# A change to a kernel

A Trainium2 kernel in raw Bass. Each change is traced through the code before it is run; then its result is given, and at the end why.

## The inputs

From the reference program:

~~~python
D_MODEL = 1024
BATCH = 1
SEQ = 128
DEPTH = 1
DEC_BATCH = 1
DEC_SEQ = 256
PAST_LEN = 128
GRID_W = 64
D_CONV = D_MODEL
D_RNN = D_MODEL
N_RNN_HEADS = 8
RNN_HEAD_DIM = D_RNN // N_RNN_HEADS
CONV_MIX_W = 3
CONV_MIX_LEFT = 1
RNN_CONV_W = 4
RNN_CONV_LEFT = 2
RG_C = 8.0
N_GROUPS = 4
EXPERTS_PER_GROUP = 8
N_EXPERTS = N_GROUPS * EXPERTS_PER_GROUP
TOP_K = 2
D_EXPERT = 512
EPS = 1e-6
D_IN = 3 * D_CONV + 2 * D_RNN + 2 * D_MODEL
IN_SPLITS = (D_CONV, 2 * D_CONV, 3 * D_CONV, 3 * D_CONV + D_RNN, 3 * D_CONV + 2 * D_RNN,
             3 * D_CONV + 2 * D_RNN + D_MODEL)
F32 = jnp.float32
kernel_name = 'hybrid_conv_rglru_hmoe_diffusion_step'
~~~

The reference program's inputs, by name, type and shape:

~~~text
x_prompt: float32 [1, 128, 1024]
x_sample: float32 [1, 256, 1024]
state_rnn: float32 [1, 1, 2, 1024]
c: float32 [1, 1024]
c_ctx: float32 [1024]
w_ada: float32 [1, 1024, 6144]
b_ada: float32 [1, 6144]
g_norm1: float32 [1, 1024]
g_norm2: float32 [1, 1024]
w_in: float32 [1, 1024, 7168]
conv_w: float32 [1, 3, 1024]
w_conv_out: float32 [1, 1024, 1024]
rnn_conv_w: float32 [1, 4, 1024]
rnn_conv_b: float32 [1, 1024]
w_gate_a: float32 [1, 2, 8, 128, 128]
b_gate_a: float32 [1, 2, 1024]
w_gate_x: float32 [1, 2, 8, 128, 128]
b_gate_x: float32 [1, 2, 1024]
lam: float32 [1, 2, 1024]
w_rnn_out: float32 [1, 1024, 1024]
w_o: float32 [1, 1024, 1024]
w_router_group: float32 [1, 1024, 4]
b_router_group: float32 [1, 4]
w_router_expert: float32 [1, 1024, 32]
b_router_expert: float32 [1, 32]
w1: float32 [1, 32, 1024, 512]
w3: float32 [1, 32, 1024, 512]
w2: float32 [1, 32, 512, 1024]
g_final: float32 [1024]
~~~

## The kernel

This version passes the check below. Parts that the changes do not touch are left out, as marked.

~~~python
from contextlib import ExitStack
import concourse.bass as bass
from concourse import mybir
F32 = mybir.dt.float32
F32R = mybir.dt.float32r
U32 = mybir.dt.uint32
I32 = mybir.dt.int32
ALU = mybir.AluOpType
ACT = mybir.ActivationFunctionType
AX_X = mybir.AxisListType.X
P = 128
EPS = 1e-6
RG_C = 8.0
GRID_W = 64
def layer_program(nc, x_prompt, x_sample, state_rnn, c, c_ctx, w_ada, b_ada, g_norm1, g_norm2, w_in,
# ... lines 16 to 18 left out
    D = w_o.shape[1]
    NP_TOK = x_prompt.shape[1]
    NS_TOK = x_sample.shape[1]
    T = NP_TOK + NS_TOK
    TT = T // P
    KD = D // P
    NG = w_router_group.shape[2]
    NE = w_router_expert.shape[2]
    EG = NE // NG
    FE = w1.shape[3]
    JF = FE // P
    assert NP_TOK == P and D == 1024 and FE == 512 and NS_TOK % GRID_W == 0
    CW = 512
# ... lines 32 to 34 left out
    LAP = 8
    SUBS = 3
    QUART = KD * CW // 4
    BANKS = 8
# ... lines 39 to 42 left out
    CG = 1 + NP_TOK + 1 + ROWS * (GRID_W + 1)
    CAP = 64
    OB = 4
    OC = (T - CAP) // OB
    OT = OB * OC
# ... lines 48 to 51 left out
    CVW, RCW, RCB, BGA, BGX, LAM, NPAR = 96, 120, 152, 160, 176, 192, 208
    NPA = 96
# ... lines 54 to 65 left out
    U_COL = {"b": 0, "c": D, "v": 2 * D, "xr": 3 * D, "g": 4 * D, "ma": 5 * D, "mb": 6 * D}
    stream, chunks = [], []
    def add_chunk(kind, half):
        chunks.append((kind, half))
        for m in range(CT):
            stream.append((kind, CT * half + m))
    def add_gates(b):
        for h in (2 * b, 2 * b + 1):
            for d in range(2):
# ... lines 75 to 82 stand in the diff
    START = [("par", 0), ("par", 1), ("adaR", 0), ("xT", 0), ("xT", 1), ("xT", 2), ("xT", 3), ("adaR", 1),
             ("adaC", 0), ("xT", 4), ("xT", 5), ("xT", 6), ("xT", 7), ("adaR", 2), ("adaC", 1),
             ("adaC", 2), ("adaR", 3), ("adaC", 3)]
    stream += START
# ... lines 87 to 110 left out
    N_OF = {s: n for n, s in enumerate(stream)}
# ... lines 112 to 117 left out
    with ExitStack() as ctx:
        def sb(name, shape, dt=F32):
            return ctx.enter_context(nc.sbuf_tensor(name, shape, dt))
        def sem(name):
            return ctx.enter_context(nc.semaphore(name))
        CHUNK = 4 * KD * CW
        HALF = P // 2
        assert CAP == HALF
        TROWS = 80
# ... lines 127 to 141 left out
        cp = over("cp", "cp", [P, 2 * 4 * CG])
        h_hl = over("h_hl", "ra", [P, 2, KD, T], F32R)
        mod_sb = over("mod_sb", "gw", [P, 3, 2, D])
        x_T = over("x_T", "ra", [P, KD, HALF])
# ... lines 146 to 154 left out
        slot6 = over("slot6", "lru", [P, KD * CW], offset=4 * KD * T)
        slot7 = over("slot7", "lru", [P, KD * CW], offset=4 * KD * T + CHUNK)
        row_junk = over("row_junk", "lru", [P, D], offset=4 * KD * T + 2 * CHUNK)
        assert 4 * KD * T + 2 * CHUNK + 4 * D <= sizes["lru"] + sizes["sub"]
        oh = sb("oh", [P, 2 * TT * 2 * NE + TT * NE + TT * 2 * 2 * CAP])
        pT = sb("pT", [P, NPAR])
        ident = sb("ident", [P, P])
        ones = sb("ones", [P, P])
        before = sb("before", [P, P])
# ... lines 164 to 169 stand in the diff
        A1 = sb("A1", [P, KD, 2])
        sp = sb("sp", [P, 6, 16])
        rate = sb("rate", [P, 2, 16])
        stc = sb("stc", [P, 16])
        stat = sb("stat", [P, 3, 3, TT])
# ... lines 175 to 178 left out
        rt = sb("rt", [P, TT, 64])
        rti = sb("rti", [P, TT, 16], U32)
        rank = sb("rank", [P, TT, 2])
# ... lines 182 to 187 left out
        weight_col = sb("weight_col", [CAP, 4])
        idx = [sb(f"idx{s}", [CAP, 1], U32) for s in range(2)]
# ... lines 190 to 192 left out
        bank = [ctx.enter_context(nc.psum_tensor(f"bank{i}", [P, 512], F32)) for i in range(BANKS)]
        x_in_rows = xcy[:, 0:TT * D].rearrange("p (t d) -> p t d", t=TT)
        oh_u = oh[:, :].bitcast(U32)
        n_oh = TT * 2 * NE
        pick = oh[:, 0:n_oh].rearrange("p (t k e) -> p t k e", t=TT, k=2)
        tok_oh = oh[:, n_oh:2 * n_oh].rearrange("p (t k e) -> p t k e", t=TT, k=2)
# ... lines 199 to 204 stand in the diff
        G1, A2, B2 = mod_sb[:, 0], mod_sb[:, 1], mod_sb[:, 2]
        x_rows = hg[:, :].rearrange("p (t d) -> p t d", t=TT)
        xc = xcy[:, :].rearrange("p (k t) -> p k t", k=KD)
# ... lines 208 to 213 left out
        xs = lru[:, 0:TT * D].rearrange("p (t d) -> p t d", t=TT)
        junk = lru[:, TT * D:TT * D + D]
        SA = lru[:, 0:KD * T].rearrange("p (k t) -> p k t", k=KD)
# ... lines 217 to 220 left out
        gfin = cp[:, 2 * D:3 * D]
# ... lines 222 to 232 left out
        h2 = xcy[:, 0:2 * D].rearrange("p (b d) -> p b d", b=2)
        x1T = xcy[:, 2 * D:3 * D].rearrange("p (k t) -> p k t", k=KD)
# ... lines 235 to 259 left out
        tile_done = sem("tile_done")
        bank_free = [sem(f"bank_free{s}") for s in range(BANKS)]
# ... lines 262 to 294 left out
        mod_out = sem("modulation_out")
        mod_in = [sem(f"modulation_in{v}") for v in range(4)]
        gfin_in = sem("g_final_in")
# ... lines 298 to 303 stand in the diff
        both_ready = sem("both_ready")
        wr_ready = sem("router_times_gain")
        places_ready = sem("places_ready")
        step_p = sem("gpsimd_step")
        onehots_ready = sem("onehots_ready")
# ... lines 309 to 315 left out
        idx_ready = sem("idx_ready")
        gathers_begun = sem("gathers_begun")
        xg_in = [sem(f"xg_in{s}") for s in range(2)]
        xg_used = sem("xg_transposed")
        xT_a = sem("x_blocks_by_scalar")
        xT_v = sem("x_blocks_by_vector")
# ... lines 322 to 362 left out
        def wait_tile(eng, name):
            eng.wait_ge(tile_done, N_OF[name] + 1)
        def wait_read(eng, name):
            n = N_OF[name]
            eng.wait_ge(bank_free[n % BANKS], n // BANKS + 1)
# ... lines 368 to 398 left out
                wait_tile(eng, ("wo", TT - 1, chunks[n][1]))
# ... lines 400 to 417 left out
        def wait_weights(eng, i, s, w):
            n = moe_slot(s, w)
            before_moe = N1 // SLOTS if n in IN_RING else 0
            eng.wait_ge(moe_landed[n], 16 * (i * (3 * LAP // MSLOTS) + (3 * s + w) // MSLOTS + 1 + before_moe))
        @block.sync
        def _(eng):
# ... lines 424 to 451 left out
            wait_tile(eng, ("yb", KD - 1))
            eng.wait_ge(mod_out, 16)
            def load_mod(v, dst):
                eng.dma_start(dst, mod_rows_v[:, v, :].partition_broadcast(P)).then_inc(mod_in[v], 16)
# ... lines 456 to 475 left out
            load(1, 1, 2)
            wait_chunk_used(eng, N1 - SLOTS + 3)
            load(2, 2, 0)
# ... lines 479 to 484 stand in the diff
                multiplied_in(e - 3)
                load(e, s, 0)
                multiplied_out(e - 3)
# ... lines 488 to 490 left out
            for s in range(3, LAP):
                load_expert(s, s)
            with eng.Fori(1, NE // LAP) as i:
                for s in range(LAP):
                    load_expert(i * LAP + s, s)
# ... lines 496 to 512 left out
        def _(eng):
            eng.memset(ident[:, :], 0.0).then_inc(consts, 1)
            eng.memset(ones[:, :], 1.0).then_inc(consts, 1)
# ... lines 516 to 518 left out
            eng.affine_select(out=before[:, :], in_=ones[:, :], compare_op=ALU.is_gt, fill=0.0,
                              base=0, pattern=[[1, P]], channel_multiplier=-1).then_inc(consts, 1)
            eng.iota(iota[:, :], pattern=[[1, T]], base=0, channel_multiplier=0,
                     allow_small_or_imprecise_dtypes=True).then_inc(consts, 1)
            eng.iota(tok[:, :, :], pattern=[[0, 2], [P, TT]], base=-UNUSED, channel_multiplier=1,
# ... lines 524 to 530 stand in the diff
                                       bounds_check=T - 1, oob_is_err=False).then_inc(xg_in[s], 16)
            def token_column(e, s):
                eng.tensor_copy(token_col[:, s:s + 1], slot_token[:, bass.ds(e, 1)]).then_inc(token_cols, 1)
# ... lines 534 to 536 left out
                write_lo(eng, q, lo_p)
            steps = [0]
            def then(ins):
# ... lines 540 to 578 stand in the diff
                    weight_column(i * 4 + s, s)
            eng.wait_ge(added, 6 * (NE - 1))
            for b in range(2, 4):
                eng.wait_ge(gated, 6 * (NE - 1) + b + 1)
                rows = x_rows[:, b // 2, (b % 2) * CW:(b % 2 + 1) * CW]
                eng.tensor_tensor(rows, rows, last_gated[:, b - 2, :], ALU.add).then_inc(added_last, 1)
            eng.wait_ge(flag_ready, 1)
            most = eng.value_load(flag[0:1, 0:1], min_val=0, max_val=T)
            with eng.If(most > CAP):
# ... lines 588 to 610 left out
        def _(eng):
            def open_tile(name):
                n = N_OF[name]
                if n >= BANKS:
                    eng.wait_ge(bank_free[n % BANKS], n // BANKS)
                return bank[n % BANKS]
            def transpose_params(j):
                rows = (NPA, NPAR - NPA)[j]
                ps = open_tile(("par", j))
                eng.wait_ge(params_in[j], 16 * (7 if j == 0 else 6))
                eng.transpose(ps[:, 0:rows], par_rows[0:rows, j, :], ident[0:rows, 0:rows])\
                    .then_inc(tile_done, 1)
            def transpose_x(k):
                ps = open_tile(("xT", k))
                eng.wait_ge(xs_ready, TT)
                for t in range(TT):
                    mm = eng.transpose(ps[:, t * P:(t + 1) * P], xs[:, t, k * P:(k + 1) * P], ident[:, :])
                mm.then_inc(tile_done, 1)
            def ada_rows(j):
# ... lines 630 to 633 left out
                for k in range(KD):
                    g = 32 * (k % 4)
                    mm = eng.matmul(ps[g:g + 32, :], cvec[:, k, :], slot_k(n)[:, k, :], start=(k < 4), stop=(k >= 4))
                mm.then_inc(tile_done, 1)
            def ada_columns(j):
                ps = open_tile(("adaC", j))
                rows = arow[:, j, :] if j < 4 else arow_late
                eng.wait_ge(selectors, 1)
                wait_read(eng, ("adaR", j))
                for m in range(CT):
                    mm = eng.matmul(ps[:, 2 * m:2 * m + 2], rows[:, m * P:(m + 1) * P], selc[:, :],
                                    start=True, stop=True)
                mm.then_inc(tile_done, 1)
            def transpose_mod():
# ... lines 648 to 651 left out
                eng.transpose(ps[0:2 * 4 * KD, 0:P], mod2[:, :, :, :].rearrange("p c v k -> p (c v k)"), ident[:, :])\
                    .then_inc(tile_done, 1)
            def router_constants():
# ... lines 655 to 658 left out
                for cnd in range(2):
                    for k in range(KD):
                        mm = eng.matmul(ps[:, 64 * cnd:64 * cnd + NG + NE], mod2[:, cnd, 1, k:k + 1].to_broadcast([P, P]),
                                        wr[:, k, :], start=(k == 0), stop=(k == KD - 1))
                mm.then_inc(tile_done, 1)
            def first_project(kind, x):
# ... lines 665 to 673 left out
                for m in range(SUBS):
                    wait_split(eng, m)
                    for k in range(KD):
                        mm = eng.matmul(tiles[m][:, 0:T], pairs[m][:, 1, k, :], x[:, 0, k, :],
# ... lines 678 to 680 left out
            def project(kind, half, x, ms=range(CT), ready=None):
                for m in ms:
                    ps = open_tile((kind, CT * half + m))
                    q = quarter_of(kind, CT * half + m)
                    _, pair = quarter(q)
                    wait_split(eng, q)
                    for k in range(KD):
# ... lines 688 to 691 left out
                        mm = eng.matmul(ps[:, 0:T], pair[:, 0, k, :], x[:, 0, k, :],
                                        start=False, stop=(k == KD - 1))
                    mm.then_inc(tile_done, 1)
            def gates(b):
                for h in (2 * b, 2 * b + 1):
                    eng.wait_ge(xc_ready, h + 1)
                    for d in range(2):
                        for x in range(2):
                            ps = open_tile(("gate", h, d, x))
                            eng.matmul(ps[:, 0:TG], gw[:, x, d, h, :], xc[:, h, :],
                                       start=True, stop=True).then_inc(tile_done, 1)
# ... lines 703 to 730 left out
            eng.transpose(ps[0:16, 0:P], stc[:, :], ident[:, :]).then_inc(tile_done, 1)
            def out_rows(t, half, between=()):
                ps = open_tile(("wo", t, half))
                n = C_OF[("wo", half)]
                wait_chunk(eng, n)
                for k in range(KD):
                    if t == 0 and half == 0:
                        eng.wait_ge(merged_ready, k + 1)
                    if k == KD // 2:
                        for name in between:
                            tile_work[name[0]](*name[1:])
                    mm = eng.matmul(ps[:, :], SA[:, k, t * P:(t + 1) * P], slot_k(n)[:, k, :],
                                    start=(k == 0), stop=(k == KD - 1))
                mm.then_inc(tile_done, 1)
            def transpose_x1(t, half):
                ps = open_tile(("x1T", t, half))
                eng.wait_ge(x1_ready, 2 * t + half + 1)
                for m in range(4):
                    k = 4 * half + m
                    mm = eng.transpose(ps[:, m * P:(m + 1) * P], x_rows[:, t, k * P:(k + 1) * P], ident[:, :])
                mm.then_inc(tile_done, 1)
            def route(t):
                ps = open_tile(("route", t))
                eng.wait_ge(wr_ready, 2)
                for k in range(KD):
                    if k % 4 == 0:
                        wait_read(eng, ("x1T", t, k // 4))
# ... lines 758 to 763 stand in the diff
                for u in range(t):
                    eng.matmul(ps[:, 0:NE], ones[:, :], both[:, u, :], start=(u == 0), stop=False)
                eng.matmul(ps[:, 0:NE], before[:, :], both[:, t, :], start=(t == 0), stop=True)\
                    .then_inc(tile_done, 1)
            def count_tokens():
                ps = open_tile(("count",))
                for t in range(TT):
# ... lines 771 to 796 stand in the diff
                for k in range(KD):
                    b, m = k // 4, k % 4
                    mm = eng.transpose(bank[b][:, m * P:m * P + TROWS], rows[0:TROWS, k, :], ident[0:TROWS, 0:TROWS])
                mm.then_inc(xg_used, 1)
            def sum_weights():
                eng.wait_ge(weights_ready, TT)
                for t in range(TT):
                    for k in range(2):
                        mm = eng.matmul(bank[7][0:CAP, 0:NE], rank_oh[:, t, k, 0, :], pick[:, t, k, :],
                                        start=(t == 0 and k == 0), stop=(t == TT - 1 and k == 1))
                mm.then_inc(weights_done, 1)
            def spread(i, s, e, bs):
                eng.wait_ge(y_lo_done, e + 1)
                eng.wait_ge(onehot_ready, e + 1)
                for b in bs:
# ... lines 812 to 814 left out
                    elif b == 2:
                        eng.wait_ge(slot_weights, 1)
                    eng.matmul(bank[SPREAD[b % 3]][:, :], token_oh[s % 2][:, t * P:(t + 1) * P], y_hl[:, half, :],
# ... lines 818 to 825 stand in the diff
                w1_k, w3_k = (moe_slots[moe_slot(s, w)].rearrange("p (k n) -> p k n", k=KD) for w in range(2))
                ps = bank[2]
                for k in range(KD):
                    if k == 3:
                        between()
                    eng.matmul(ps[HALF:P, :], x_T[:, k, :], w1_k[:, k, :], start=(k == 0), stop=(k == KD - 1))
                    mm = eng.matmul(ps[0:HALF, :], x_T[:, k, :], w3_k[:, k, :], start=(k == 0), stop=(k == KD - 1))
                mm.then_inc(h13_done, 1)
            def z_times(i, s, e, first):
                eng.wait_ge(zT_in, e + 1)
                if not first:
# ... lines 837 to 839 left out
                ps = bank[4]
                for j in range(JF):
                    eng.matmul(ps[0:HALF, :], zT_buf[:, j * HALF:(j + 1) * HALF], w[:, j, 0:CW],
                               start=(j == 0), stop=(j == JF - 1))
                    mm = eng.matmul(ps[HALF:P, :], zT_buf[:, j * HALF:(j + 1) * HALF], w[:, j, CW:D],
                                    start=(j == 0), stop=(j == JF - 1))
                mm.then_inc(y_done, 1)
            def transpose_z(e):
                eng.wait_ge(z_ready, e + 1)
                rows = z_rows.rearrange("t (j p) -> t j p", j=JF)
                for j in range(JF):
                    mm = eng.transpose(bank[6][:, j * P:j * P + TROWS], rows[0:TROWS, j, :], ident[0:TROWS, 0:TROWS])
                mm.then_inc(zT_done, 1)
            def expert(i, s, last=False):
                e = i * LAP + s
                first = isinstance(i, int) and i == 0 and s == 0
                def spread_before(bs):
                    if not first:
# ... lines 858 to 872 stand in the diff
                for s in range(LAP):
                    expert(i, s)
            for s in range(LAP):
                expert(NE // LAP - 1, s, last=(s == LAP - 1))
            spread(NE // LAP - 1, LAP - 1, NE - 1, range(6))
            eng.wait_ge(flag_ready, 1)
            most = eng.value_load(flag[0:1, 0:1], min_val=0, max_val=T)
            with eng.If(most > CAP):
                eng.wait_ge(added, 6 * NE - 2)
                eng.wait_ge(added_last, 2)
                for b in range(OB):
                    for t in range(TT):
                        for k in range(2):
                            eng.wait_ge(o_onehot, (b * TT + t) * 2 + k + 1)
                            mm = eng.matmul(bank[0][0:OC, b * NE:(b + 1) * NE],
                                            orank[:, b * OC:(b + 1) * OC], tok_oh[:, t, k, :],
                                            start=(t == 0 and k == 0), stop=(t == TT - 1 and k == 1))
                            mm.then_inc(o_table, 1)
                eng.wait_ge(o_list, 1)
                with eng.Fori(0, NE) as e:
                    eng.wait_ge(o_xg_in, e * (16 * OB) + 16 * OB)
                    for b in range(OB):
                        rows = oxg[0:OC, b, :].rearrange("t (p k) -> t k p", k=KD)
                        eng.wait_ge(o_xgT, e * (2 * OB) + 2 * b + 1)
                        for k in range(KD):
                            mm = eng.transpose(bank[k // 4][:, (k % 4) * OC:(k % 4 + 1) * OC],
                                               rows[:, k, :], ident[0:OC, 0:OC])
                        mm.then_inc(o_trans, 1)
# ... lines 901 to 903 left out
                    for j in range(JF):
                        eng.wait_ge(o_z, e * JF + j + 1)
                        for m in range(2):
                            w = ring[:, m, :].rearrange("p (k n) -> p k n", k=KD)
                            for k in range(KD):
                                mm = eng.matmul(bank[2 + m][:, 0:OT], w[:, k, j * P:(j + 1) * P],
                                                oxgT[:, k, :], start=(k == 0), stop=(k == KD - 1))
                            mm.then_inc(o_prod, 1)
# ... lines 912 to 914 left out
                    for b in range(OB):
                        eng.wait_ge(o_y, e * (2 * OB) + 2 * b + 1)
                        for half in range(2):
                            for j in range(JF):
                                mm = eng.matmul(bank[4 + half][0:OC, :], oz[:, j, b * OC:(b + 1) * OC],
                                                w[:, j, half * 512:(half + 1) * 512],
                                                start=(j == 0), stop=(j == JF - 1))
                        mm.then_inc(o_down, 1)
        @block.scalar
        def _(eng):
            steps = [0]
            def then(ins):
                ins.then_inc(step_a, 1)
                steps[0] += 1
                eng.wait_ge(step_a, steps[0])
            def tile(name):
                n = N_OF[name]
                eng.wait_ge(tile_done, n + 1)
                return bank[n % BANKS], bank_free[n % BANKS]
            fed = [0]
            def feed(last_q):
                while fed[0] <= min(last_q, NQ - 1):
# ... lines 937 to 941 left out
                    eng.activation(pair[:, 0], src, ACT.Copy).then_inc(hi_ready, 1)
# ... lines 943 to 1095 left out
            for kind, dst in (("ma", SA), ("mb", SB)):
                for k in range(KD):
# ... lines 1098 to 1102 left out
                    if kind == "mb":
                        eng.wait_ge(hg_ready, KD)
                        eng.activation(hs_hl[:, 0, k, :], hs[:, k, :], ACT.Copy).then_inc(act_hi, 1)
# ... lines 1106 to 1108 left out
            for k in range(KD):
                feed_behind("yb", k)
                if k == CT - 1:
                    ps, free = tile(("modT",))
                    eng.activation(mod_rows, ps[0:2 * 4 * KD, 0:P], ACT.Copy).then_inc(free, 1)
                    wait_read(eng, ("modT",))
                    eng.dma_start(mod_dram[:, :], mod_rows).then_inc(mod_out, 16)
                if k == 2:
                    for kk in range(KD):
                        wait_read(eng, ("b", kk))
                        eng.activation(h_hl[:, 0, kk, :], ya_in[:, kk, :], ACT.Copy).then_inc(act_hi, 1)
# ... lines 1120 to 1126 stand in the diff
            eng.dma_start(state_new[0, 0].rearrange("d (k p) -> (d k) p", p=P), st_sb)\
                .then_inc(state_out, 16)
            def x1_copy(t, half):
                ps, free = tile(("x1T", t, half))
                if half == 0 and t >= 1:
                    wait_tile(eng, ("route", t - 1))
                eng.activation(x1T[:, 4 * half:4 * half + 4, :].rearrange("p k t -> p (k t)"),
                               ps[:, :], ACT.Copy).then_inc(free, 1)
            def square(t):
                eng.wait_ge(x1_ready, 2 * t + 2)
                eng.activation(row_junk[:, :], x_rows[:, t, :], ACT.Square, accum_out=stat[:, 1, 0, t:t + 1])\
# ... lines 1138 to 1142 left out
            def store(t):
                eng.wait_ge(h2_ready, t + 1)
                eng.dma_start(h2_dram[t * P:(t + 1) * P, :], h2[:, t % 2, :]).then_inc(h2_out[t], 16)
            def top_exps(t):
                eng.wait_ge(tops_ready, t + 1)
                eng.activation(rt[:, t, 0:NG], lg[:, t, 0:NG], ACT.Exp, bias=rt[:, t, 32:33],
                               accum_out=rt[:, t, 33:34])
                eng.activation(rt[:, t, 34:35], rt[:, t, 35:36], ACT.Exp).then_inc(texp_ready, 1)
# ... lines 1151 to 1153 left out
            x1_copy(0, 1)
            square(1)
            root(1)
# ... lines 1157 to 1172 stand in the diff
                eng.wait_ge(zT_done, e + 1)
                eng.activation(zT_buf[:, :].rearrange("p (j t) -> p j t", j=JF),
                               bank[6][:, :].rearrange("p (j t) -> p j t", j=JF)[:, :, 0:HALF], ACT.Copy)\
                    .then_inc(zT_in, 1)
            def y_hi(i, s, e):
# ... lines 1178 to 1180 left out
                for half in range(2):
                    rows = slice(half * HALF, (half + 1) * HALF)
                    eng.activation(y_hl[rows, half, :], bank[4][rows, :], ACT.Copy).then_inc(y_hi_done, 1)
            def expert(i, s, last=False):
                e = i * LAP + s
                eng.wait_ge(h13_done, e + 1)
                if not (isinstance(i, int) and i == 0 and s == 0):
                    eng.wait_ge(z_ready, e)
                eng.activation(sil, bank[2][HALF:P, :], ACT.Silu).then_inc(silu_done, 1)
                if not last:
# ... lines 1191 to 1197 stand in the diff
                for s in range(LAP):
                    expert(i, s)
            for s in range(LAP):
                expert(NE // LAP - 1, s, last=(s == LAP - 1))
            eng.wait_ge(flag_ready, 1)
            most = eng.value_load(flag[0:1, 0:1], min_val=0, max_val=T)
            with eng.If(most > CAP):
                with eng.Fori(0, NE) as e:
                    for b in range(OB):
                        eng.wait_ge(o_trans, e * OB + b + 1)
                        eng.activation(oxgT[:, 0:4, b * OC:(b + 1) * OC],
                                       bank[0][:, 0:4 * OC].rearrange("p (k t) -> p k t", k=4),
                                       ACT.Copy).then_inc(o_xgT, 1)
                    for j in range(JF):
                        eng.wait_ge(o_prod, e * (2 * JF) + 2 * j + 1)
                        eng.wait_ge(o_z, e * JF + j + 1)
                        eng.activation(osil, bank[2][:, 0:OT], ACT.Silu).then_inc(o_silu, 1)
                    for b in range(OB):
                        eng.wait_ge(o_down, e * OB + b + 1)
                        eng.activation(oy[0:OC, 0:512], bank[4][0:OC, :], ACT.Copy).then_inc(o_y, 1)
# ... lines 1218 to 1237 left out
        def _(eng):
            steps = [0]
            def then(ins):
                ins.then_inc(step_v, 1)
                steps[0] += 1
                eng.wait_ge(step_v, steps[0])
            def tile(name):
                n = N_OF[name]
                eng.wait_ge(tile_done, n + 1)
                return bank[n % BANKS], bank_free[n % BANKS]
            eng.memset(cvec[:, :, :], 0.0).then_inc(cvec_zero, 1)
# ... lines 1249 to 1255 left out
            def mean_square(norm, sl):
                eng.tensor_scalar(stat[:, norm, 1, sl], stat[:, norm, 0, sl], 1.0 / D, EPS,
                                  ALU.mult, ALU.add).then_inc(mean_ready, 1)
# ... lines 1259 to 1271 left out
            def ada_columns(j):
                ps, free = tile(("adaC", j))
                bias = pT[:, BADA + CT * j:BADA + CT * (j + 1)]
                for cnd in range(2):
# ... lines 1276 to 1279 left out
                    last = eng.tensor_tensor(
# ... lines 1281 to 1458 left out
            def router_constants():
                ps, free = tile(("rc",))
                eng.wait_ge(bias_in, 32)
                for cnd in range(2):
                    last = eng.tensor_tensor(rc[:, cnd, :], ps[:, 64 * cnd:64 * cnd + NG + NE], br[:, :], ALU.add)
                last.then_inc(free, 1)
# ... lines 1465 to 1467 left out
                ps, free = tile(("yb", k))
# ... lines 1469 to 1473 left out
            for k in range(KD):
# ... lines 1475 to 1478 left out
                wait_read(eng, ("yb", k))
                eng.tensor_tensor(SA[:, k, :], SA[:, k, :], SB[:, k, :], ALU.add).then_inc(merged_ready, 1)
            def residual(t, half):
                cnd = 0 if t == 0 else 1
                cols = slice(half * CW, (half + 1) * CW)
                ps, free = tile(("wo", t, half))
                if half or t:
                    eng.wait_ge(x1_ready, 2 * t + half)
                eng.tensor_tensor(wo_tmp, ps[:, :], G1[:, cnd, cols], ALU.mult).then_inc(free, 1)
                eng.wait_ge(free, N_OF[("wo", t, half)] // BANKS + 1)
                eng.tensor_tensor(x_rows[:, t, cols], x_rows[:, t, cols], wo_tmp, ALU.add).then_inc(x1_ready, 1)
            def mean(t):
                eng.wait_ge(ssq_ready, TT + t + 1)
                mean_square(1, slice(t, t + 1))
            def over_root(t):
                eng.wait_ge(rms_ready, t + 2)
# ... lines 1495 to 1506 stand in the diff
                ps, free = tile(("route", t))
                wait_read(eng, ("rc",))
                eng.scalar_tensor_tensor(out=lg[:, t, 0:NG], in0=ps[:, 0:NG], scalar=stat[:, 1, 0, t:t + 1],
                                         in1=rc[:, cnd, 0:NG], op0=ALU.mult, op1=ALU.add)
                eng.scalar_tensor_tensor(out=le[:, t, :], in0=ps[:, NG:NG + NE], scalar=stat[:, 1, 0, t:t + 1],
                                         in1=rc[:, cnd, NG:], op0=ALU.mult, op1=ALU.add).then_inc(free, 1)
                wait_read(eng, ("route", t))
# ... lines 1514 to 1523 left out
                for k in range(2):
                    last = eng.tensor_scalar(pick[:, t, k, :], iota[:, 0:NE], r[:, 46 + k:47 + k], None,
# ... lines 1526 to 1532 left out
            def weights(t):
                r = rt[:, t, :]
                eng.wait_ge(texp_ready, t + 1)
                then(eng.tensor_scalar(r[:, 48:49], r[:, 34:35], 1.0, None, ALU.add))
                then(eng.tensor_tensor(r[:, 49:50], r[:, 48:49], r[:, 33:34], ALU.mult))
                then(eng.reciprocal(wts[:, t, 0:1], r[:, 49:50]))
                then(eng.tensor_tensor(wts[:, t, 1:2], wts[:, t, 0:1], r[:, 34:35], ALU.mult))
                for k in range(2):
                    last = eng.tensor_scalar(pick[:, t, k, :], pick[:, t, k, :], wts[:, t, k:k + 1], None, ALU.mult)
# ... lines 1542 to 1557 stand in the diff
            eng.wait_ge(x_again, 32)
            eng.wait_ge(consts, 6)
            residual(0, 0)
# ... lines 1561 to 1575 stand in the diff
            mean(2)
            over_root(2)
            choose(2)
            norm2(2)
            place(2)
            ps, free = tile(("count",))
# ... lines 1582 to 1592 stand in the diff
                eng.wait_ge(token_cols, e + 1)
                if not (isinstance(e, int) and e < 2):
                    eng.wait_ge(spread_done, e * 6 - 6)
                eng.tensor_scalar(token_oh[s % 2][:, :], iota[:, :], token_col[:, s % 4:s % 4 + 1], None, ALU.is_equal)\
                    .then_inc(onehot_ready, 1)
            def y_lo(e):
                for half in range(2):
                    rows, others = (slice(h * HALF, (h + 1) * HALF) for h in (half, 1 - half))
                    eng.wait_ge(y_hi_done, e * 2 + half + 1)
                    last = eng.tensor_tensor(y_hl[others, half, :], bank[4][rows, :], y_hl[rows, half, :].bitcast(F32),
                                             ALU.subtract)
                last.then_inc(y_lo_done, 1)
            def add_spread(i, s, e, bs):
                def gate(b):
# ... lines 1607 to 1610 left out
                    eng.tensor_tensor(y_gated[:, b % 3, :], bank[SPREAD[b % 3]][:, :],
                                      G2[:, 0 if t == 0 else 1, half * CW:(half + 1) * CW], ALU.mult).then_inc(gated, 1)
                def add(b):
# ... lines 1614 to 1617 left out
                    rows = x_rows[:, t, half * CW:(half + 1) * CW]
                    eng.tensor_tensor(rows, rows, y_gated[:, b % 3, :], ALU.add).then_inc(added, 1)
# ... lines 1620 to 1623 left out
            def expert(i, s, last=False):
                e = i * LAP + s
                first = isinstance(i, int) and i == 0 and s == 0
# ... lines 1627 to 1630 left out
                if not first:
                    eng.wait_ge(zT_done, e)
                eng.scalar_tensor_tensor(out=z, in0=bank[2][0:HALF, :].rearrange("t (p j) -> t p j", j=JF),
# ... lines 1634 to 1636 left out
                if not last:
                    rows_copy(e + 1)
                if not first:
                    add_spread(i if s else i - 1, (s - 1) % LAP, e - 1, range(3, 6))
                token_onehot(e, s)
                y_lo(e)
            rows_copy(0)
            for t in range(TT):
                weights(t)
            eng.wait_ge(weights_done, 1)
            eng.tensor_copy(slot_weight[:, :], bank[7][0:CAP, 0:NE]).then_inc(slot_weights, 1)
            eng.wait_ge(mod_in[3], 16)
            for s in range(LAP):
                expert(0, s)
            with eng.Fori(1, NE // LAP - 1) as i:
                for s in range(LAP):
                    expert(i, s)
            for s in range(LAP):
                expert(NE // LAP - 1, s, last=(s == LAP - 1))
            def gate_last(b):
# ... lines 1657 to 1661 left out
                eng.tensor_tensor(dst, bank[SPREAD[b % 3]][:, :],
                                  G2[:, 0 if t == 0 else 1, half * CW:(half + 1) * CW], ALU.mult).then_inc(gated, 1)
            def add_last(b):
# ... lines 1665 to 1668 left out
                rows = x_rows[:, t, half * CW:(half + 1) * CW]
                eng.tensor_tensor(rows, rows, part, ALU.add).then_inc(added, 1)
# ... lines 1671 to 1680 left out
            eng.wait_ge(gfin_in, 16)
            def add_experts(t, w, done, then):
# ... lines 1683 to 1686 left out
                eng.tensor_tensor(x_rows[:, t, :], x_rows[:, t, :], y0, ALU.add).then_inc(done, 1)
            eng.wait_ge(flag_ready, 1)
            most = eng.value_load(flag[0:1, 0:1], min_val=0, max_val=T)
            with eng.If(most > CAP):
# ... lines 1691 to 1702 left out
                eng.tensor_scalar(olist_f, bank[0][0:OC, 0:OB * NE], float(UNUSED), None, ALU.add).then_inc(o_list, 1)
# ... lines 1704 to 1708 left out
                with eng.Fori(0, NE) as e:
# ... lines 1710 to 1714 left out
                    for j in range(JF):
                        eng.wait_ge(o_silu, e * JF + j + 1)
                        eng.wait_ge(o_prod, e * (2 * JF) + 2 * j + 2)
                        eng.tensor_tensor(oz[:, j, :], bank[3][:, 0:OT], osil, ALU.mult).then_inc(o_z, 1)
# ... lines 1719 to 1777 left out
~~~

## The check

Each version is built for the chip and then run in the instruction-level simulator with its race detector on. The run must end, and the outputs must be finite and agree with the reference within bounds. A version can fail by a data race, a semaphore race, a deadlock, NaN or inf, wrong values, a read of memory that it has not written, or a refusal by the build. The simulator fills memory that was never written with NaN and refuses most reads of bytes that still belong to an earlier tile.

## Change 1, to the kernel above

~~~diff
--- before.py
+++ after.py
@@ -75,8 +75,8 @@
                 for x in range(2):
                     stream.append(("gate", h, d, x))
     WO_ON = [("wo", 0, 0), ("wo", 0, 1), ("x1T", 0, 0), ("x1T", 0, 1), ("wo", 1, 0), ("route", 0), ("wo", 1, 1),
-             ("wo", 2, 0), ("x1T", 1, 0), ("x1T", 1, 1), ("rank", 0), ("route", 1), ("x1T", 2, 0), ("wo", 2, 1),
-             ("rank", 1), ("x1T", 2, 1), ("route", 2), ("rank", 2), ("count",), ("list",)]
+             ("rank", 0), ("x1T", 1, 0), ("x1T", 1, 1), ("wo", 2, 0), ("route", 1), ("x1T", 2, 0), ("wo", 2, 1),
+             ("rank", 1), ("x1T", 2, 1), ("route", 2), ("rank", 2), ("count",), ("x0",), ("list",)]
     assert TT == 3
     W_IN = [("xr", 0), 0, ("xr", 1), ("c", 0), 1, ("v", 0), ("b", 0), 2, ("g", 0), ("c", 1), 3, ("v", 1),
             ("b", 1), ("g", 1), ("ma", 0), ("ma", 1), ("mb", 0), ("mb", 1)]
@@ -164,6 +164,7 @@
         iota = sb("iota", [P, T])
         tok = sb("tok", [P, 2, TT])
         cvec = sb("cvec", [P, KD, 32])
+        assert TT * CAP <= 32 * KD
         selc = sb("selc", [P, 2])
         mod = sb("mod", [P, 2 * KD, 2])
         mod2 = sb("mod2", [P, 2, 4, KD])
@@ -199,6 +200,8 @@
         both = oh[:, 2 * n_oh:2 * n_oh + TT * NE].rearrange("p (t e) -> p t e", t=TT)
         rank_oh = oh[:, 2 * n_oh + TT * NE:2 * n_oh + TT * NE + TT * 2 * 2 * CAP]\
             .rearrange("p (t k c r) -> p t k c r", t=TT, k=2, c=2)
+        sel = cvec[:, :, :].rearrange("p k n -> p (k n)")[:, 0:TT * CAP].rearrange("p (t c) -> p t c", t=TT)
+        x1_gained = cp[:, 2 * D:3 * D]
         rc = pT[:, 0:2 * (NG + NE)].rearrange("p (c e) -> p c e", c=2)
         xTr = hg[:, :].rearrange("p (k t) -> p k t", k=KD)
         gw = gate_w[:, :].rearrange("p (x d h j) -> p x d h j", x=2, d=2, h=KD)
@@ -298,6 +301,9 @@
         state_out = sem("state_out")
         x1_ready = sem("x1_ready")
         h2_ready = sem("h2_ready")
+        x1_gain = sem("x1_times_gain")
+        sel_ready = sem("first_expert_onehots")
+        x0_used = sem("first_rows_used")
         h2_out = [sem(f"h2_out{t}") for t in range(TT)]
         tops_ready = sem("tops_ready")
         texp_ready = sem("top_exps_ready")
@@ -479,6 +485,7 @@
             eng.wait_ge(h2_ready, TT)
             load(2, 2, 1)
             load_mod(3, G2)
+            eng.dma_start(gfin, g_final.partition_broadcast(P)).then_inc(gfin_in, 16)
             multiplied_in(0)
             load(2, 2, 2)
             def load_expert(e, s):
@@ -524,7 +531,7 @@
                      allow_small_or_imprecise_dtypes=True).then_inc(consts, 1)
             def gather(e, s):
                 eng.tensor_copy(idx[s][:, :], lists[:, bass.ds(e, 1)]).then_inc(idx_ready, 1)
-                eng.wait_ge(idx_ready, e + 1)
+                eng.wait_ge(idx_ready, e)
                 eng.sem_inc(gathers_begun, 1)
                 eng.indirect_dma_start(out=xg[0:CAP, s, :], out_offset=None, in_=h2_dram[:, :],
                                        in_offset=bass.IndirectOffsetOnAxis(ap=idx[s][:, 0:1], axis=0),
@@ -540,39 +547,49 @@
                 ins.then_inc(step_p, 1)
                 steps[0] += 1
                 eng.wait_ge(step_p, steps[0])
-            def places(t):
-                r = rt[:, t, :]
+            def times_gain(t, half):
+                cols = slice(half * CW, (half + 1) * CW)
+                eng.wait_ge(x1_ready, 2 * t + half + 1)
+                if t:
+                    eng.wait_ge(h2_ready, t)
+                eng.tensor_tensor(x1_gained[:, cols], x_rows[:, t, cols], A2[:, 0 if t == 0 else 1, cols],
+                                  ALU.mult).then_inc(x1_gain, 1)
+            def token_rows(t):
                 eng.wait_ge(both_ready, t + 1)
-                then(eng.tensor_scalar(r[:, 52:54], r[:, 46:48], float(NE // 2), 2.0, ALU.is_lt, ALU.mult))
-                eng.tensor_scalar(r[:, 50:52], r[:, 46:48], float(NE // 2), float(CAP - 1), ALU.is_ge, ALU.mult)
-                then(eng.tensor_scalar(r[:, 52:54], r[:, 52:54], -1.0, None, ALU.add))
-                for k in range(2):
-                    eng.tensor_scalar(rank_oh[:, t, k, :, :], iota[:, 0:CAP].unsqueeze(1).to_broadcast([P, 2, CAP]),
-                                      r[:, 52 + k:53 + k], r[:, 50 + k:51 + k], ALU.mult, ALU.add)
                 for k in range(2):
                     last = eng.tensor_scalar(tok_oh[:, t, k, :], pick[:, t, k, :], tok[:, k, t:t + 1], None,
                                              ALU.mult)
                 last.then_inc(places_ready, 1)
-            for t in range(TT):
-                places(t)
+            wait_read(eng, ("yb", KD - 1))
+            eng.wait_ge(mod_in[2], 16)
+            times_gain(0, 0)
+            times_gain(0, 1)
+            times_gain(1, 0)
+            token_rows(0)
+            times_gain(1, 1)
+            times_gain(2, 0)
+            token_rows(1)
+            times_gain(2, 1)
+            token_rows(2)
             wait_read(eng, ("list",))
             eng.wait_ge(flag_ready, 1)
             for t in range(TT):
                 eng.wait_ge(h2_out[t], 16)
-            for e in range(2):
-                gather(e, e)
-                token_column(e, e)
+            token_column(0, 0)
+            gather(1, 1)
+            token_column(1, 1)
             eng.wait_ge(slot_weights, 1)
             for e in range(2):
                 weight_column(e, e)
             for e in range(2, 4):
-                eng.wait_ge(xg_used, e - 1)
+                if e >= 3:
+                    eng.wait_ge(xg_used, e - 2)
                 gather(e, e % 2)
                 token_column(e, e)
                 weight_column(e, e)
             with eng.Fori(1, NE // 4) as i:
                 for s in range(4):
-                    eng.wait_ge(xg_used, i * 4 + (s - 1))
+                    eng.wait_ge(xg_used, i * 4 + (s - 2))
                     gather(i * 4 + s, s % 2)
                     eng.wait_ge(z_ready, i * 4 + (s - 3))
                     token_column(i * 4 + s, s)
@@ -758,6 +775,18 @@
                     mm = eng.matmul(ps[:, 0:NG + NE], x1T[:, k, :], wr_gain[:, 0 if t == 0 else 1, k, :],
                                     start=(k == 0), stop=(k == KD - 1))
                 mm.then_inc(tile_done, 1)
+            def first_rows(t, ks=range(KD)):
+                ps = bank[N_OF[("x0",)] % BANKS]
+                if t == 0 and ks[0] == 0:
+                    open_tile(("x0",))
+                rows = h2[:, t % 2, :].rearrange("t (p k) -> t k p", k=KD)
+                eng.wait_ge(sel_ready, t + 1)
+                eng.wait_ge(h2_ready, t + 1)
+                for k in ks:
+                    mm = eng.matmul(ps[:, k * HALF:(k + 1) * HALF], rows[:, k, :], sel[:, t, :],
+                                    start=(t == 0 and k == 0), stop=(t == TT - 1 and k == KD - 1))
+                if ks[-1] == KD - 1:
+                    mm.then_inc(tile_done if t == TT - 1 else x0_used, 1)
             def rank_tokens(t):
                 ps = open_tile(("rank", t))
                 eng.wait_ge(both_ready, t + 1)
@@ -771,26 +800,45 @@
                     mm = eng.matmul(ps[:, 0:NE], ones[:, :], both[:, t, :], start=(t == 0),
                                     stop=(t == TT - 1))
                 mm.then_inc(tile_done, 1)
-            def list_tokens():
-                ps = open_tile(("list",))
-                eng.wait_ge(onehots_ready, TT)
-                for t in range(TT):
+            def list_tokens(ts):
+                ps = bank[N_OF[("list",)] % BANKS]
+                if ts[0] == 0:
+                    open_tile(("list",))
+                eng.wait_ge(onehots_ready, ts[-1] + 1)
+                eng.wait_ge(places_ready, ts[-1] + 1)
+                for t in ts:
                     for k in range(2):
                         mm = eng.matmul(ps[:, 0:NE], rank_oh[:, t, k, :, :].rearrange("p c r -> p (c r)"), tok_oh[:, t, k, :],
                                         start=(t == 0 and k == 0), stop=(t == TT - 1 and k == 1))
-                mm.then_inc(tile_done, 1)
-            tile_work = {"wo": out_rows, "x1T": transpose_x1, "route": route, "rank": rank_tokens,
-                         "count": count_tokens, "list": list_tokens}
-            between = {("wo", 1, 0): [("x1T", 0, 0), ("x1T", 0, 1)], ("wo", 2, 1): [("x1T", 2, 0)]}
-            inside = [name for names in between.values() for name in names]
-            for name in WO_ON:
-                if name in between:
-                    out_rows(*name[1:], between[name])
-                elif name not in inside:
-                    tile_work[name[0]](*name[1:])
-            for b in range(BANKS):
-                uses = (len(stream) - b + BANKS - 1) // BANKS
-                eng.wait_ge(bank_free[b], uses)
+                if ts[-1] == TT - 1:
+                    mm.then_inc(tile_done, 1)
+            def out_with_transposes(t, half, *blocks):
+                out_rows(t, half, [("x1T", *b) for b in blocks])
+            tile_work = {"x1T": transpose_x1}
+            out_rows(0, 0)
+            out_rows(0, 1)
+            out_with_transposes(1, 0, (0, 0), (0, 1))
+            route(0)
+            out_rows(1, 1)
+            rank_tokens(0)
+            out_with_transposes(2, 0, (1, 0), (1, 1))
+            route(1)
+            out_with_transposes(2, 1, (2, 0))
+            rank_tokens(1)
+            first_rows(0, range(0, 4))
+            transpose_x1(2, 1)
+            route(2)
+            first_rows(0, range(4, KD))
+            first_rows(1)
+            list_tokens(range(0, 2))
+            rank_tokens(2)
+            count_tokens()
+            first_rows(2)
+            list_tokens(range(2, 3))
+            def banks_read(which):
+                for b in which:
+                    uses = (len(stream) - b + BANKS - 1) // BANKS
+                    eng.wait_ge(bank_free[b], uses)
             def transpose_rows(e, s, land):
                 eng.wait_ge(xg_in[s], land)
                 rows = xg[:, s, :].rearrange("t (p k) -> t k p", k=KD)
@@ -818,8 +866,8 @@
                                start=True, stop=True).then_inc(spread_done, 1)
             def hidden(i, s, e, first, between):
                 eng.wait_ge(xT_a, e + 1)
-                eng.wait_ge(xT_v, e + 1)
                 if not first:
+                    eng.wait_ge(xT_v, e)
                     eng.wait_ge(z_ready, e)
                 wait_weights(eng, i, s, 0)
                 wait_weights(eng, i, s, 1)
@@ -858,15 +906,14 @@
                         spread(i if s else i - 1, (s - 1) % LAP, e - 1, bs)
                 hidden(i, s, e, first, lambda: spread_before(range(3)))
                 if first:
+                    banks_read(range(BANKS))
                     sum_weights()
                 if not last:
-                    transpose_rows(e + 1, 1 - s % 2, 16 * (i * (LAP // 2) + (s + 1) // 2 + 1))
+                    transpose_rows(e + 1, 1 - s % 2, 16 * (i * (LAP // 2) + (s + 1) // 2 + (1 - s % 2)))
                 spread_before(range(3, 6))
                 transpose_z(e)
                 z_times(i, s, e, first)
-            for _ in range(4):
-                eng.matmul(bank[7][:, 0:T], ones[:, :], iota[:, :], start=True, stop=True)
-            transpose_rows(0, 0, 16)
+            banks_read((2, N_OF[("x0",)] % BANKS))
             for s in range(LAP):
                 expert(0, s)
             with eng.Fori(1, NE // LAP - 1) as i:
@@ -1120,7 +1167,6 @@
             follow("ya", 0)
             follow("ya", 1)
             wait_tile(eng, ("yb", KD - 1))
-            eng.dma_start(gfin, g_final.partition_broadcast(P)).then_inc(gfin_in, 16)
             ps, free = tile(("state",))
             eng.activation(st_sb, ps[0:16, 0:P], ACT.Copy).then_inc(free, 1)
             wait_read(eng, ("state",))
@@ -1157,16 +1203,18 @@
             store(0)
             x1_copy(1, 0)
             x1_copy(1, 1)
+            store(1)
             x1_copy(2, 0)
             square(2)
             x1_copy(2, 1)
             root(2)
-            store(1)
             store(2)
+            ps, _ = tile(("x0",))
+            eng.activation(x_T[:, 0:4, :].rearrange("p k t -> p (k t)"), ps[:, 0:4 * HALF], ACT.Copy).then_inc(xT_a, 1)
             for t in range(TT):
                 top_exps(t)
             def rows_copy(e):
-                eng.wait_ge(xg_used, e + 1)
+                eng.wait_ge(xg_used, e)
                 eng.activation(x_T[:, 0:4, :], bank[0][:, :].rearrange("p (m t) -> p m t", m=4)[:, :, 0:HALF], ACT.Copy)\
                     .then_inc(xT_a, 1)
             def zT_copy(e):
@@ -1191,7 +1239,6 @@
                     rows_copy(e + 1)
                 zT_copy(e)
                 y_hi(i, s, e)
-            rows_copy(0)
             for s in range(LAP):
                 expert(0, s)
             with eng.Fori(1, NE // LAP - 1) as i:
@@ -1495,12 +1542,13 @@
                 then(eng.reciprocal(stat[:, 1, 0, t:t + 1], stat[:, 1, 2, t:t + 1]))
             def norm2(t):
                 cnd = 0 if t == 0 else 1
+                eng.wait_ge(x1_gain, 2 * t + 2)
                 if t >= 2:
                     eng.wait_ge(h2_out[t - 2], 16)
-                then(eng.scalar_tensor_tensor(out=h2[:, t % 2, :], in0=x_rows[:, t, :],
-                                              scalar=stat[:, 1, 0, t:t + 1], in1=A2[:, cnd, :],
-                                              op0=ALU.mult, op1=ALU.mult))
-                eng.tensor_tensor(h2[:, t % 2, :], h2[:, t % 2, :], B2[:, cnd, :], ALU.add).then_inc(h2_ready, 1)
+                    eng.wait_ge(x0_used, t - 1)
+                eng.scalar_tensor_tensor(out=h2[:, t % 2, :], in0=x1_gained,
+                                         scalar=stat[:, 1, 0, t:t + 1], in1=B2[:, cnd, :],
+                                         op0=ALU.mult, op1=ALU.add).then_inc(h2_ready, 1)
             def choose(t):
                 r, u = rt[:, t, :], rti[:, t, :]
                 cnd = 0 if t == 0 else 1
@@ -1542,16 +1590,18 @@
                 last.then_inc(weights_ready, 1)
             def place(t):
                 ps, free = tile(("rank", t))
-                eng.wait_ge(x1_ready, min(2 * t + 5, 2 * TT))
+                then(eng.tensor_copy(rt[:, t, 55:56], ps[:, 0:1]))
+                eng.tensor_scalar(sel[:, t, :], iota[:, 0:CAP], rt[:, t, 55:56], both[:, t, 0:1],
+                                  ALU.is_equal, ALU.mult).then_inc(sel_ready, 1)
+                eng.wait_ge(x1_ready, 4 if t == 0 else 2 * TT)
                 for k in range(2):
                     ins = eng.tensor_tensor(rank_m[:, k, :], ps[:, 0:NE], pick[:, t, k, :], ALU.mult)
                 ins.then_inc(free, 1)
                 wait_read(eng, ("rank", t))
                 then(eng.reduce_sum(rank[:, t, :], rank_m[:, :, :], AX_X))
-                eng.wait_ge(places_ready, t + 1)
                 for k in range(2):
-                    last = eng.tensor_scalar(rank_oh[:, t, k, :, :], rank_oh[:, t, k, :, :], rank[:, t, k:k + 1],
-                                             None, ALU.is_equal)
+                    last = eng.tensor_scalar(rank_oh[:, t, k, :, :], iota[:, 0:CAP].unsqueeze(1).to_broadcast([P, 2, CAP]),
+                                             rank[:, t, k:k + 1], None, ALU.is_equal)
                 last.then_inc(onehots_ready, 1)
             for v in range(3):
                 eng.wait_ge(mod_in[v], 16)
@@ -1561,15 +1611,15 @@
             residual(0, 1)
             mean(0)
             over_root(0)
+            residual(1, 0)
             norm2(0)
-            residual(1, 0)
             choose(0)
             residual(1, 1)
             mean(1)
             over_root(1)
+            place(0)
+            norm2(1)
             residual(2, 0)
-            norm2(1)
-            place(0)
             choose(1)
             residual(2, 1)
             place(1)
@@ -1582,11 +1632,13 @@
             eng.reduce_max(cmax[:, :], ps[:, 0:NE], AX_X).then_inc(free, 1)
             wait_read(eng, ("count",))
             eng.tensor_copy(flag[:, :], cmax[:, :]).then_inc(flag_ready, 1)
+            ps, free = tile(("x0",))
+            eng.tensor_copy(x_T[:, 4:8, :].rearrange("p k t -> p (k t)"), ps[:, 4 * HALF:KD * HALF]).then_inc(free, 1)
             ps, free = tile(("list",))
             eng.tensor_scalar(slot_token[:, :], ps[:, 0:NE], float(UNUSED), None, ALU.add)
             eng.tensor_scalar(lists[:, :], ps[0:CAP, 0:NE], float(UNUSED), None, ALU.add).then_inc(free, 1)
             def rows_copy(e):
-                eng.wait_ge(xg_used, e + 1)
+                eng.wait_ge(xg_used, e)
                 eng.tensor_copy(x_T[:, 4:8, :], bank[1][:, :].rearrange("p (m t) -> p m t", m=4)[:, :, 0:HALF])\
                     .then_inc(xT_v, 1)
             def token_onehot(e, s):
~~~

### Trace

1. Hunks in order.
 - WO_ON: moves `("rank",0)` and `("wo",2,0)`, adds `("x0",)`.
 - `sel` over `cvec`, with an assert; `x1_gained` over `cp[:, 2D:3D]`.
 - New semaphores `x1_gain`, `sel_ready`, `x0_used`.
 - The `gfin` load moves from the scalar queue to sync, after `h2_ready`.
 - Gpsimd: `gather` counts from expert 1; `times_gain` and `token_rows` replace `places`; `xg_used` waits change.
 - Tensor: `first_rows`, split `list_tokens`, explicit order, `banks_read`, `hidden` waits, `transpose_rows` landing counts; the warm-up matmuls and `transpose_rows(0, 0, 16)` go.
 - Scalar: `store(1)` earlier, x0 copy into `x_T[:, 0:4]`, `rows_copy` waits for `e`, the call `rows_copy(0)` goes.
 - Vector: `norm2`, `place`, order, x0 copy into `x_T[:, 4:8]`, `rows_copy` waits for `e`.

2. Does `tile_done` still count in stream order? The tensor engine completes wo00, wo01, x1T00, x1T01, wo10, route0, wo11, rank0, x1T10, x1T11, wo20, route1, x1T20, wo21, rank1, x1T21, route2, rank2, count, x0, list. That is the new WO_ON. The early parts of x0 and list do not touch `tile_done`: `mm.then_inc(tile_done if t == TT - 1 else x0_used, 1)`, and `if ts[-1] == TT - 1`.

3. Can the early opening of x0 block? Its place is 19 in WO_ON, so its bank was last used by place 11, route1, freed in `choose(1)`. List at 20 follows x1T20 at 12, freed by `x1_copy(2,0)`. Neither reader needs x0 or list, so the opening proceeds.

4. Does x0 accumulate correctly? Eight 64-column pieces fill 512 fp32, one bank. `start` is true only at t=0, k=0. The Trainium skill's PSUM page says such a write clears the written-bits of the whole bank on the written quadrants, and later writes with clear bits overwrite. Pieces k=1..7 therefore overwrite at t=0 and add at t=1 and 2. The value is the transposed h2 times the one-hot, in the same `(p k)` split as `transpose_rows`.

5. Is `sel` right and ordered? `place` copies rank column 0 through `then`, then compares with iota and multiplies by `both[:, t, 0:1]`. `both` was written in `choose(t)`; the rank tile the vector engine waited on had itself waited on `both_ready`. The overlay needs 3*64 = 192 of 256 columns, and the `cvec` matmuls finished many tiles earlier.

6. Is `x1_gained` safe? `times_gain(t)` waits `h2_ready >= t` before rewriting; `norm2(t)` waits `x1_gain >= 2t+2`. At t=2: counts 2 and 6, both reachable. `gfin` now lands in the same bytes after `eng.wait_ge(h2_ready, TT)`, so the last reader has finished. The pool waits `mod_in[2]` only; `router_constants` takes row 1 as the shift, which suggests A2 is row 2, but the `load_mod` calls are left out.

7. Does norm2(2) overwrite h2 slot 0 too early? It waits `h2_out[0]` at 16 and `x0_used >= 1`, which follows all eight pieces of t=0. That closes the reuse.

8. Do the engines wait in a circle there? Vector `norm2(1)` needs pool's four products; the pool needs x1_ready 4, given by `residual(1,1)`, and both_ready 1, given by `choose(0)`. Both precede it. `store(1)` needs h2_ready 2, independent of later scalar work. No cycle shows.

9. The removed wait `places_ready` in `place`: `weights` later overwrites `pick`, which pool reads in `token_rows`. `list_tokens` waits `places_ready` up to 3, and vector waits on the list tile before `weights`. Ordered. The `x1_ready` value 4 in `place(0)` matches `residual(1,1)` just before it.

10. Gather counts. Slot 1 gets experts 1, 3, 5; slot 0 gets 2, 4, 6. Landing for e=0: slot 1, 16*(0+0+1)=16. For s=1: slot 0, 16*(1+0)=16. For s=7: slot 0, 64, which is gathers 2, 4, 6, 8. For i=1, s=0: slot 1, 80, gathers 1 to 9 odd. Reuse: gather 3 waits `xg_used` 1, gather 4 waits 2. `idx_ready` reaches e. All agree. `gathers_begun` now totals 31; no wait on it is printed, so it stays undecided.

11. Who fills `x_T` for expert 0? Scalar writes blocks 0..3 from x0 and increments `xT_a` to 1. Vector writes blocks 4..7 from x0 and increments only that bank's `free`. `hidden(0)` waits `xT_a >= 1`, and beforehand `banks_read((2, N_OF[("x0",)] % BANKS))`. It does not wait on `xT_v`, since that wait now sits under `if not first`. So far the two halves are ordered before the matmuls.

12. Are all calls of `rows_copy(0)` gone? The scalar call is deleted, in the hunk beside `zT_copy` and `y_hi`. The vector program prints its own, between `y_lo(e)` and the weights:
 `rows_copy(0)`
 `for t in range(TT): weights(t)`
No hunk covers it. The last hunk stops at the definition of the vector `rows_copy` and only changes its wait.

13. What does that leftover call do? It waits `xg_used >= 0`, true at once, then copies `bank[1]` into `x_T[:, 4:8]` and raises `xT_v` to 1. Bank 1 holds no transposed expert rows yet: `transpose_rows(0,0,16)` is gone. The good half of x_T for expert 0 is overwritten with leftover tile data.

14. Is that write ordered against `hidden(0)`? The tensor engine starts after the x0 copy's `free` and bank 2's last read. The leftover copy comes later on vector, after list's two `tensor_scalar`, and nothing in `hidden(0)` waits on it. Its matmuls read `x_T[:, 4..7]`. The first wait that follows the leftover copy is `sum_weights` on `weights_ready`, after `hidden(0)`. So a write and reads of the same SBUF bytes have no order.

15. Does it go further? `hidden(1)` waits `xT_v >= 1`, which the leftover already gave, so it need not wait for `rows_copy(1)`, and each later expert is one count short. Bank 1 itself is safe at first: `transpose_rows(1)` follows `sum_weights`, hence follows the leftover read. But `rows_copy(1)` into `x_T[:, 4:8]` is also unordered with the reads of `hidden(1)`.

16. Weighing. The tile order, landing counts and overlays close. The leftover vector `rows_copy(0)` is unconditional and leaves unordered accesses on every schedule; wrong values would follow too, but the race on `x_T` is met first, during expert 0. The left-out waiters of `gathers_begun` are only a lesser doubt. The forecast is a data race.

Verdict before the run: it fails with a data race (chance of passing: 4 in 100).

### Result

The version failed with a data race.

~~~text
PsumBankConflict: PSUM bank conflict (core 0): Activation READ(bank0) and the earlier DVE READ(bank0) both use PSUM bank 0, partitions 0-31, and nothing orders them: the earlier instruction is DVE instruction #378 and engine Activation is only synchronized with DVE instructions through #370.
Prior Instruction I-6909 : DVE TensorCopy wait:S[tile_done]>=161 out=[dt.float32@x_T_54_set+256:[[512, 128], [1, 256]]] in=[dt.float32@bank0_set+256:[[512, 128], [1, 256]]]  update:S[bank_free0]++1
Current Instruction I-5700 : ACT Activation wait:S[tile_done]>=161 out=[dt.float32@x_T_54_set:[[512, 128], [1, 256]]] in=[dt.float32@bank0_set:[[512, 128], [1, 256]], 0, 1, 0] func=ActivationFunctionType.Copy  update:S[x_blocks_by_scalar]++1
~~~

## Trying a fix

The message names two reads of `bank0`: the DVE copy #378 into `x_T[:, 4:8]`, which raises `bank_free0`, and the Activation copy into `x_T[:, 0:4]`, which raises `x_blocks_by_scalar` (`xT_a`). Both wait only for `tile_done` 161, the `x0` tile. Activation is synchronized with DVE only through #370. The change packed all eight blocks into one bank and gave its halves to two engines; `rows_copy` reads banks 0 and 1 separately. A repair can order the two readers. A vector wait for `xT_a` 1 does so, and makes the x0 `free` follow both reads. Step 12's vector `rows_copy(0)` is a second fault: it copies bank 1 over expert 0's blocks and raises `xT_v` one count early, so it must go.

~~~diff
--- before.py
+++ after.py
@@ -1634,4 +1634,5 @@
             eng.tensor_copy(flag[:, :], cmax[:, :]).then_inc(flag_ready, 1)
             ps, free = tile(("x0",))
+            eng.wait_ge(xT_a, 1)
             eng.tensor_copy(x_T[:, 4:8, :].rearrange("p k t -> p (k t)"), ps[:, 4 * HALF:KD * HALF]).then_inc(free, 1)
             ps, free = tile(("list",))
@@ -1693,5 +1694,4 @@
                 token_onehot(e, s)
                 y_lo(e)
-            rows_copy(0)
             for t in range(TT):
                 weights(t)
~~~

The scalar copy needs only the x0 tile and work that precedes the vector copy, so the new wait closes no circle. With the leftover call gone, `rows_copy(1)` raises `xT_v` to 1, which `hidden(1)` expects. Doubts remain over the left-out waiters of `gathers_begun`, now 31 in total, and over expert 0's buffers, which may share bytes with `h2` while `store(2)` still reads it. A pass is somewhat more likely than not. Chance of passing: 66 in 100.

The patched version passed the check.

The run confirms that the new wait leaves no circle and that both edits together pass; the patched version was not run on a chip. This cures the fault: the two reads of the x0 bank are now ordered. It gives up the overlap of the two half copies and keeps the rest of the change. The removal of `rows_copy(0)` was not tested alone. The forecast's doubts over the waiters of `gathers_begun` and over buffers sharing bytes with `h2` were guesses at left-out lines.

## Why change 1 failed

The rule that decides the case is on the Trainium skill's PSUM page: two engines may not access one bank and quadrant at once, reads against reads included, even at disjoint columns. A shared wait on the matmul does not separate them. In the kernel before the change the two `rows_copy` functions were safe because scalar reads `bank[0]` and vector reads `bank[1]`. On a chip an overlap raises `PSUM_COLLISION` (status 1004) and mostly returns wrong data, so harm is possible; this is not run.

The trace in hindsight. The forecast of a data race was right, but it rested on a different cause: the leftover vector `rows_copy(0)`, not the two readers of the x0 bank. Step 11 described both x0 copies and asked only whether they precede the matmuls; it never asked whether the two reads share a bank. Step 16's claim that the race on `x_T` is met first is false: the run stopped at the two reads of bank 0. The leftover call of steps 12 to 14 is real in the printed code, and the patched version deletes it, but no run shows its race. The last sentence of step 15 is false. In `hidden(1)` the call `between()` at `k == 3` runs `spread`, which waits `y_lo_done >= 1`. The vector engine raises that count in `y_lo(0)`, after `rows_copy(1)`, so the reads of blocks 4 to 7 by `hidden(1)` are ordered after that copy even with `xT_v` one count early. Step 6 leaned on left-out `load_mod` calls, and steps 5 and 8 on left-out lines of `choose`. The doubt about `gathers_begun` was not settled by the failure; the patched version passed with its total of 31.

To carry over. When a change splits the evacuation of one PSUM tile between the scalar and vector engines, compute the bank of each read and look for an order between them; disjoint columns and a common wait on the matmul do not separate two reads of the same bank and quadrant.
